# A change to a kernel

A Trainium2 kernel in Tile. Each change is traced through the code before it is run; then its result is given, and at the end why.

## The inputs

From the reference program:

~~~python
D_MODEL = 1024
BATCH = 1
SEQ = 4096
DEPTH = 1
DEC_BATCH = 8
DEC_SEQ = 8
PAST_LEN = 4096
PAGE_SIZE = 128
HEAD_DIM = 64
ATTN_HEADS = D_MODEL // 128
KV_HEADS = max(1, ATTN_HEADS // 4)
Q_PER_KV = ATTN_HEADS // KV_HEADS
ATTN_DIM = ATTN_HEADS * HEAD_DIM
KV_DIM = KV_HEADS * HEAD_DIM
WINDOW = 128
ATTN_BLOCK = WINDOW
MEM_HEADS = 4
MEM_DIM = MEM_HEADS * HEAD_DIM
N_MEM = 256
CONV_DIM = D_MODEL - ATTN_DIM - MEM_DIM
CONV_W = 3
CONV_BUF = CONV_W - 1
MIX_DIM = CONV_DIM + ATTN_DIM + MEM_DIM
IN_DIM = 4 * CONV_DIM + 2 * ATTN_DIM + 2 * KV_DIM + 2 * MEM_DIM
RMS_EPS = 1e-6
kernel_name = "hymba_conv_swa_sink_memxattn_step"
_drawn_inputs = setup_inputs
def setup_inputs(seed: int = 0) -> dict:
    key = jax.random.key(seed)
    ks = jax.random.split(key, 20)
    f32 = jnp.float32
    nrm = lambda k, shp, sc: jax.random.normal(k, shp, f32) * sc
    return {
        "x_prompt": nrm(ks[0], (BATCH, SEQ, D_MODEL), 1.0),
        "x_sample": nrm(ks[1], (DEC_BATCH, DEC_SEQ, D_MODEL), 1.0),
        "mem_prompt": nrm(ks[2], (BATCH, N_MEM, D_MODEL), 1.0),
        "cache_win_k": nrm(ks[3], (DEPTH, DEC_BATCH, WINDOW, KV_HEADS, HEAD_DIM), 1.0),
        "cache_win_v": nrm(ks[4], (DEPTH, DEC_BATCH, WINDOW, KV_HEADS, HEAD_DIM), 1.0),
        "state_conv": nrm(ks[5], (DEPTH, DEC_BATCH, CONV_BUF, CONV_DIM), 1.0),
        "cache_mem_k": nrm(ks[6], (DEPTH, DEC_BATCH, N_MEM, MEM_HEADS, HEAD_DIM), 1.0),
        "cache_mem_v": nrm(ks[7], (DEPTH, DEC_BATCH, N_MEM, MEM_HEADS, HEAD_DIM), 1.0),
        "norm_pre": 1.0 + nrm(ks[8], (DEPTH, D_MODEL), 0.05),
        "norm_post": 1.0 + nrm(ks[9], (DEPTH, D_MODEL), 0.05),
        "norm_mem": 1.0 + nrm(ks[10], (DEPTH, D_MODEL), 0.05),
        "w_in": nrm(ks[11], (DEPTH, D_MODEL, IN_DIM), D_MODEL ** -0.5),
        "conv_w": nrm(ks[12], (DEPTH, CONV_W, CONV_DIM), CONV_W ** -0.5),
        "attn_sinks": nrm(ks[13], (DEPTH, ATTN_HEADS), 0.5),
        "w_mem_kv": nrm(ks[14], (DEPTH, D_MODEL, 2 * MEM_DIM), D_MODEL ** -0.5),
        "w_out": nrm(ks[15], (DEPTH, MIX_DIM, D_MODEL), MIX_DIM ** -0.5),
    }
def setup_inputs(seed=0):
    import zlib
    import numpy as np
    out = dict(_drawn_inputs(seed))
    spreads = {}
    factors = {'attn_sinks': 8.0}
    for name, (base, spread) in spreads.items():
        noise = np.random.default_rng([zlib.crc32(name.encode()), seed]).standard_normal(out[name].shape)
        drawn = base * np.exp(spread * noise) if base else spread * noise
        out[name] = jnp.asarray(drawn.astype(out[name].dtype))
    for name, factor in factors.items():
        out[name] = (out[name] * factor).astype(out[name].dtype)
    return out
~~~

## The kernel

This version passes the check below. Parts that the changes do not touch are left out, as marked.

~~~python
from contextlib import ExitStack
import concourse.bass as bass
import concourse.tile as tile
from concourse import mybir
from concourse.masks import make_identity
from concourse._compat import with_exitstack
F32 = mybir.dt.float32
F32R = mybir.dt.float32r
U8 = mybir.dt.uint8
AF = mybir.ActivationFunctionType
ALU = mybir.AluOpType
AX = mybir.AxisListType
P = 128
D = 1024
KT = D // P
KH = KT // 2
HD = 64
NS = 64
NB = 8
NT = 4096 + NS
HW = 260
NBLK = NT // (2 * HW)
CT = 256
# ... lines 24 to 27 left out
PRODUCTS = (("A11", "B11"), ("A12", "B21"), ("S2", "T2"), ("S3", "T3"), ("S1", "T1"), ("S4", "B22"), ("A22", "T4"))
NP_ = len(PRODUCTS)
PHASES = (((8, 9), (14, 15), (16, 17), (12, 13)), ((0, 1), (2, 3), (4, 5), (6, 7)), ((10, 11), (18, 19), (20, 21)))
PLAIN_BLOCKS = 2
def f(ap):
    return ap.bitcast(F32)
@with_exitstack
def hybrid_layer(ctx: ExitStack, tc: tile.TileContext, a: dict):
    nc = tc.nc
    TE, V, S, G, DMA = nc.tensor, nc.vector, nc.scalar, nc.gpsimd, nc.sync
    const = ctx.enter_context(tc.tile_pool(name="const", bufs=1))
    tiny = ctx.enter_context(tc.tile_pool(name="tiny", bufs=3))
    gpre = const.tile([P, KT], F32, name="gpre")
    DMA.dma_start(gpre, a["gpre"])
# ... lines 42 to 44 left out
    G.memset(mhalf, -0.5)
    gmem = const.tile([P, KT], F32, name="gmem")
    convw = const.tile([P, 2, 3], F32, name="convw")
    zs = const.tile([P, 14, NS], F32, name="zs")
    mix_s = const.tile([P, 8, NS], F32, name="mix_s")
    rowd = [tc.dram_tile([2 * HW], F32, name=f"rowd{b}") for b in range(NBLK)]
    hd = [{o: tc.dram_tile([P, KH, HW], F32, name=f"hd{b}_{o}") for o in ("B12", *(o for _, o in PRODUCTS))}
          for b in range(NBLK)]
# ... lines 53 to 56 left out
    pa = ExitStack()
    wa = pa.enter_context(tc.tile_pool(name="wa", bufs=3 * NP_))
    wb_stack = ExitStack()
    wb = wb_stack.enter_context(tc.tile_pool(name="wb", bufs=NP_, side="right"))
    psa = ExitStack()
    hxp = pa.enter_context(tc.tile_pool(name="hx", bufs=6))
    hp = pa.enter_context(tc.tile_pool(name="hp", bufs=2))
    own = ExitStack()
    def open_phase(ph):
        nonlocal tp, zp, natp, pa2, pa1
        tp = own.enter_context(tc.tile_pool(name=f"t{ph}", bufs=(6, 9, 4)[ph]))
        if ph == 0:
            natp = own.enter_context(tc.tile_pool(name="nat", bufs=2))
        zp = own.enter_context(tc.tile_pool(name=f"z{ph}", bufs=(5, 7, 3)[ph]))
        if ph != 1:
            psa.close()
            pa2 = psa.enter_context(tc.tile_pool(name=f"pa{ph}", bufs=2, space=bass.MemoryType.PSUM))
            if ph == 2:
                pa1 = psa.enter_context(tc.tile_pool(name="pa1", bufs=1, space=bass.MemoryType.PSUM))
    tp = zp = natp = pa2 = pa1 = None
    def accumulator(i, w, name):
        if w == 2:
            return pa2.tile([P, 2, 512], F32, tag="xy"[i % 2], name=name, bufs=2 if pa1 is None else 1)
        return pa1.tile([P, 1, 512], F32, tag="xy"[i % 2], name=name)
    def z_tile(w, name):
        return zp.tile([P, w, 2, HW], F32, tag=f"z{w}", name=name)
    late = []
    def flush():
# ... lines 85 to 92 stand in the diff
        return (wa if qi < 3 else wb).tile([P, 2, 512], F32R, tag="w", name=name)
    def w_raw(pair, o):
        return a["w_in"][pair[int(o[1]) - 1]][:, 512 * (int(o[2]) - 1) : 512 * int(o[2])]
    def w_split(w, raw):
        S.copy(w[:, 0], raw)
        V.tensor_tensor(w[:, 1], raw, f(w[:, 0]), op=ALU.subtract)
    def w_load(ph, qi, o):
        pair = PHASES[ph][qi]
        raw = temp(f"wr{ph}_{qi}{o}")[:, :512]
        DMA.dma_start(raw, w_raw(pair, o) if o[0] == "A" else sd[pair][o])
        return raw
    def w_sums(pair, step, keep):
        t = sums_of.setdefault(pair, {})
        if step == 0:
            for o in ("A21", "A22", "A11", "A12"):
                t[o] = temp(f"ws{pair[0]}{o}")[:, :512]
                DMA.dma_start(t[o], w_raw(pair, o))
        elif step == 1:
            s1 = temp(f"ws{pair[0]}S1")[:, :512]
            V.tensor_tensor(s1, t["A21"], t["A22"], op=ALU.add)
            V.tensor_tensor(t["A22"], s1, t["A11"], op=ALU.subtract)
            keep("S2", t["A22"])
            V.tensor_tensor(t["A21"], t["A11"], t["A21"], op=ALU.subtract)
            keep("S3", t["A21"])
            keep("S1", s1)
        else:
            V.tensor_tensor(t["A12"], t["A12"], t["A22"], op=ALU.subtract)
            keep("S4", t["A12"])
    sums_of = {}
    def to_dram(pair):
        sd[pair] = {}
        def keep(o, t):
            sd[pair][o] = tc.dram_tile([P, 512], F32, name=f"sd{pair[0]}{o}")
            store(sd[pair][o], t)
        return keep
    def x_load(b, o):
        kh, g0 = int(o[1]) - 1, (2 * b + int(o[2]) - 1) * HW
        t = hxp.tile([P, KH, HW], F32, tag="hx", name=f"x{b}{o}")
        g = g0
        while g < g0 + HW:
            src, off, n = (a["xt0"], g, 320) if g < 320 else (a["xt"][(g - 320) // 384], (g - 320) % 384, 384)
            w = min(n - off, g0 + HW - g)
            DMA.dma_start(t[:, :, g - g0 : g - g0 + w], src[:, KH * kh : KH * kh + KH, off : off + w])
            g += w
        return t
# ... lines 138 to 152 stand in the diff
            return
        b, i = divmod(j, 5)
        if i == 0:
# ... lines 156 to 178 stand in the diff
        if o in ("T1", "T2"):
            ops[o] = hxp.tile([P, KH, HW], F32, tag="hx", name=f"x{ph}_{b}{o}")
            x, y = ("B12", "B11") if o == "T1" else ("B22", "T1")
        else:
            x, y = ("B22", "B12") if o == "T3" else ("B21", "T2")
            ops[o] = ops["B12"] if o == "T3" else ops["B21"]
        V.tensor_tensor(ops[o], ops[x], ops[y], op=ALU.subtract)
        if ph == 1:
            store(hd[b][o], ops[o])
    def split(src, name):
        hi = hp.tile([P, KH, HW], F32R, tag="hi", name=f"hi{name}")
        lo = hp.tile([P, KH, HW], F32R, tag="lo", name=f"lo{name}")
        S.copy(hi, src)
        V.tensor_tensor(lo, src, f(hi), op=ALU.subtract)
        return hi, lo
    def product(w, h, bank, first=True, last=True):
        i = 0
        for k in range(KH):
            ks = slice(k * P, (k + 1) * P)
            for l, r in ((w[:, 0, ks], h[0][:, k]), (w[:, 0, ks], h[1][:, k]), (w[:, 1, ks], h[0][:, k])):
                TE.matmul(bank[:, :HW], l, r, start=first and i == 0, stop=last and i == 3 * KH - 1)
                i += 1
    def evict(p, banks, z1, z2):
        c = banks[:, :, :HW]
        h = lambda z, half: z[:, :, half]
        add = lambda dst, other: V.tensor_tensor(dst, c, other, op=ALU.add)
        if p == 0:
            S.copy(h(z2, 1), c)
# ... lines 207 to 221 left out
    def tokens(b):
        return slice(2 * HW * b, 2 * HW * (b + 1))
    def finish_parts(b, z, idx, zsi):
        z = flat(z)
        if b == 0:
            S.copy(zs[:, zsi, :], z[:, :NS])
        if idx == 0 and b == NBLK - 1:
            kl = temp("kl")
            S.copy(kl[:, :P], z[:, 2 * HW - P :])
            store(a["o_kp"], kl[:, :P])
        hi = temp(f"zh{b}_{idx}")[:, : 2 * HW].bitcast(F32R)
        S.copy(hi, z)
        lo = (temp("kl_")[:, : 2 * HW] if idx == 0 else z).bitcast(F32R)
        V.tensor_tensor(lo, z, f(hi), op=ALU.subtract)
        store(f(qd[0, idx, :, tokens(b)]), f(hi))
        store(f(qd[1, idx, :, tokens(b)]), f(lo))
    def finish_v(b, z):
        t = temp(f"v{b}")[:, : 2 * HW]
        S.copy(t, flat(z))
        if b == 0:
            S.copy(zs[:, 5, :], t[:, :NS])
        if b == NBLK - 1:
            store(a["o_vp"], t[:, 2 * HW - P :])
        store(vd[:, tokens(b)], t)
    def finish_gate(b, z, idx, zsi):
        z = flat(z)
        th = temp(f"th{b}_{idx}")[:, : 2 * HW]
        S.activation(th, z, AF.Tanh, scale=0.5)
        V.scalar_tensor_tensor(th, th, 1.0, z, op0=ALU.add, op1=ALU.mult)
        if b == 0:
            S.copy(zs[:, zsi, :], th[:, :NS])
# ... lines 253 to 257 left out
        S.activation(th, zg, AF.Tanh, scale=0.5)
        V.scalar_tensor_tensor(zg, th, 1.0, zg, op0=ALU.add, op1=ALU.mult)
    def finish_conv(b, ct, zc, zh, zg, zb):
# ... lines 261 to 264 left out
        V.scalar_tensor_tensor(zg, zb, 0.5, zg, op0=ALU.mult, op1=ALU.mult)
# ... lines 266 to 278 left out
        if b == NBLK - 1:
            store(a["o_convp"][ct], ub_prev[ct])
        acc = temp(f"cacc{b}_{ct}")[:, :n]
        parts = [(ub, acc[:, ns:n], m, None)]
        if ns:
            parts.append((us, acc[:, :ns].rearrange("p (b t) -> p b t", b=NB), 8, 1))
        for u, dst, w, batched in parts:
            for i in range(3):
                src = u[:, :, i : i + w] if batched else u[:, i : i + w]
                if i == 0:
                    V.tensor_scalar(dst, src, convw[:, ct, 0:1], None, op0=ALU.mult)
                else:
                    V.scalar_tensor_tensor(dst, src, convw[:, ct, i : i + 1], dst, op0=ALU.mult, op1=ALU.add)
        V.tensor_tensor(acc, acc, zg, op=ALU.mult)
        store(md[ct, :, tokens(b)], acc)
        if ns:
            S.copy(mix_s[:, ct, :], acc[:, :ns])
    def finish(ph, b, zz, second):
        jobs = []
        for qi, pair in enumerate(PHASES[ph]):
            z, ct = zz[qi // 2][second][:, qi % 2], pair[second]
            if ct < 8:
                if not second and qi % 2:
                    jobs.append(lambda z=z, c=ct // 4: finish_conv_gate(b, c, z))
                elif second and qi % 2:
                    z1, z2 = zz[qi // 2]
                    zq = z1[:, 0], z2[:, 0], z1[:, 1], z2[:, 1]
                    jobs.append(lambda zq=zq, c=ct // 4: finish_conv(b, c, *zq))
            elif ct == 13:
                jobs.append(lambda z=z: finish_v(b, z))
            elif ct in (8, 9, 14, 15, 16, 17):
                idx, zsi = (ct - 6, ct + 4) if ct < 12 else (ct - 10, ct - 8)
                jobs.append(lambda z=z, idx=idx, zsi=zsi: finish_gate(b, z, idx, zsi))
            else:
                idx, zsi = (0, 4) if ct == 12 else (ct - 9, ct) if ct < 12 else (ct - 15, ct - 18)
                jobs.append(lambda z=z, idx=idx, zsi=zsi: finish_parts(b, z, idx, zsi))
        return jobs
    ws = {}
    hs = {}
    xs = {}
    steps = [(ph, b, p) for ph in range(3) for b in range(0 if ph else PLAIN_BLOCKS, NBLK) for p in range(NP_)]
    open_phase(0)
    def h_load(i):
        if i < len(steps) and steps[i][0] == 2:
            ph, b, p = steps[i]
            o = PRODUCTS[p][1]
            t = hxp.tile([P, KH, HW], F32, tag="hx", name=f"x{ph}_{b}{o}")
            DMA.dma_start(t, hd[b][o])
            xs.setdefault((ph, b), {})[o] = t
    def h_split(i):
        if i < len(steps):
            ph, b, p = steps[i]
            o = PRODUCTS[p][1]
            hs[i] = split(xs[ph, b][o], f"{ph}_{b}{o}")
    def x_of(ph, b, o):
        if ph == 0:
            t = x_load(b, o)
        else:
            t = hxp.tile([P, KH, HW], F32, tag="hx", name=f"x{ph}_{b}{o}")
            DMA.dma_start(t, hd[b][o])
        xs.setdefault((ph, b), {})[o] = t
    def x_gain(b, o):
        gain(xs[0, b][o], o)
    def x_scale(b, o):
        scale(xs[0, b][o], b, o)
    def x_ready(ph, b, o):
        if ph == 0:
            x_gain(b, o)
            x_scale(b, o)
    def next_block(ph, b, p):
        nph, nb = (ph, b + 1) if b + 1 < NBLK else (ph + 1, 0)
        load = lambda o: lambda: x_of(nph, nb, o)
        ready = lambda o: lambda: x_ready(nph, nb, o)
        jobs = []
        if nph < 2:
            jobs += {0: "B11", 3: "B21 B12", 4: "B22"} .get(p, "").split() if ph == 0 else \
                    {0: "B11", 3: "B21", 4: "B12", 5: "B22"}.get(p, "").split()
# ... lines 356 to 362 stand in the diff
            if p == 6:
                jobs.append(lambda: t_sum(nph, nb, "T1"))
        return jobs
    PLAIN = (("A21", "B11", "x"), ("A11", "B11", "y"), ("A22", "B21", "x"), ("A12", "B21", "y"),
# ... lines 367 to 373 stand in the diff
    def first_fill(o, q, raw=None):
        ws[0, q, o] = w_slot(q, f"w0_{q}{o}")
        w_split(ws[0, q, o], raw0.pop((q, o)) if raw is None else raw)
    def first_sums(q, k):
        def again(o):
            t, w = temp(f"wa{q}{o}")[:, :512], ws[0, q, o]
            V.tensor_tensor(t, f(w[:, 0]), f(w[:, 1]), op=ALU.add)
            return t
        if k == 0:
            t21, t22 = again("A21"), again("A22")
            s1 = kept[q, "S1"] = temp(f"wa{q}S1")[:, :512]
            V.tensor_tensor(s1, t21, t22, op=ALU.add)
            t11 = again("A11")
            V.tensor_tensor(t22, s1, t11, op=ALU.subtract)
            V.tensor_tensor(t21, t11, t21, op=ALU.subtract)
# ... lines 389 to 436 stand in the diff
                    banks[q // 2, tag] = accumulator("xy".index(tag), 2, f"c0_{b}_{q}_{s}")
                product(ws[0, q, wo_], h0[b, ho], banks[q // 2, tag][:, q % 2], not adds, adds)
# ... lines 439 to 464 stand in the diff
            first_w("A11", q)
# ... lines 466 to 471 stand in the diff
    third = {}
    def third_start():
        keep = right.enter_context(tc.tile_pool(name="memkv", bufs=1, side="right"))
        third["mk"] = keep.tile([P, 2, 4, 256], F32R, name="mk")
        third["mkv"] = keep.tile([P, 2, 512], F32, name="mkv")
        third["pre"] = pre_stack.enter_context(tc.tile_pool(name="pre", bufs=1, side="right"))
        third["mem"] = mem_stack.enter_context(tc.tile_pool(name="mem", bufs=3, side="right"))
        third["ps"] = psa.enter_context(tc.tile_pool(name="psm", bufs=2, space=bass.MemoryType.PSUM))
        DMA.dma_start(gmem, a["gmem"])
    def mem_load(k):
        xm = third["mem"].tile([P, 256], F32, tag="xm", name=f"xm{k}")
        DMA.dma_start(xm, a["memt"][:, k, :])
        wm = third["mem"].tile([P, 512], F32, tag="wm", name=f"wm{k}")
        DMA.dma_start(wm, a["wmem"][:, k, :])
        third[k] = xm, wm
    def mem_row_sums(i):
        m, c = divmod(i, 2)
        t = temp(f"mnat{i}")[:, :512]
        DMA.dma_start(t, a["mem_n"][m * P : (m + 1) * P, 512 * c : 512 * c + 512])
        S.activation(t, t, AF.Square, accum_out=mss[:, i : i + 1])
    def mem_rms():
        V.tensor_tensor(mss[:, 0:4:2], mss[:, 0:4:2], mss[:, 1:4:2], op=ALU.add)
        V.tensor_scalar(mss[:, 0:4:2], mss[:, 0:4:2], 1.0 / D, EPS, op0=ALU.mult, op1=ALU.add)
        G.tensor_tensor(mss[:, 0:4:2], mss[:, 0:4:2], mhalf[:, 0:2], op=ALU.pow)
    def mem_product(k):
        if k == 0:
            third["acc"] = [third["ps"].tile([P, 512], F32, tag="m", name=f"mem_acc{m}") for m in range(2)]
        xm, wm = third.pop(k)
        S.mul(xm, xm, gmem[:, k : k + 1])
        for m in range(2):
            TE.matmul(third["acc"][m], xm[:, m * P : (m + 1) * P], wm, start=k == 0, stop=k == KT - 1)
    def mem_out():
        for m in range(2):
            o = third["mkv"][:, m, :]
            V.tensor_scalar(o, third["acc"][m], mss[:, 2 * m : 2 * m + 1], None, op0=ALU.mult)
            store(a["o_memk"][m * P : (m + 1) * P, :], o[:, 0:256])
            store(a["o_memv"][m * P : (m + 1) * P, :], o[:, 256:512])
    def mem_keys():
# ... lines 510 to 514 left out
        for hh in range(2):
            src = t[hh * 64 : hh * 64 + 64].rearrange("p j m k -> p j (m k)")
            hi = mk[hh * 64 : hh * 64 + 64, 0, hh:4:2, :]
            for half in (hh, 1 - hh):
                r = slice(half * 64, half * 64 + 64)
                S.copy(mk[r, 0, hh:4:2, :], src)
                V.tensor_tensor(mk[r, 1, hh:4:2, :], src, f(hi), op=ALU.subtract)
    def third_jobs(b, p):
        n = NP_ * (b - 1) + p
        jobs = []
        if 0 <= n < KT:
            jobs.append(lambda: mem_load(n))
        if 2 <= n < KT + 2:
            jobs.append(lambda: mem_product(n - 2))
        if n in (3, 5, 7, 9):
            jobs.append(lambda: mem_row_sums((n - 3) // 2))
        if n == 10:
            jobs.append(mem_rms)
        if n == 11:
            jobs.append(mem_out)
        if n == 12:
            jobs.append(mem_keys)
        if n == 13:
            jobs.append(lambda: chunk_load(0))
        return jobs
    sums_at = {(0, 3 + i): pair for i, pair in enumerate(PHASES[1])}
    sums_at |= {(1, 1 + i): pair for i, pair in enumerate(PHASES[2])}
    sums_to = {pair: to_dram(pair) for pair in sums_at.values()}
    def input_projection():
        raws = {}
        for i, (ph, b, p) in enumerate(steps):
            if ph > 0 and b == 0 and p == 0:
# ... lines 547 to 552 stand in the diff
                open_phase(ph)
                if ph == 2:
                    third_start()
            quads = range(len(PHASES[ph]))
            flush()
# ... lines 558 to 571 stand in the diff
                    def load(q=q, o=o, nph=nph):
                        raws[q] = w_load(nph, q, o)
                    def fill(q=q, o=o, nph=nph):
                        ws[nph, q, o] = w_slot(q, f"w{nph}_{q}{o}")
                        w_split(ws[nph, q, o], raws.pop(q))
                    jobs.append(load)
                    pending.setdefault(i + 1, []).append(fill)
            if p == 0:
                zz[b] = [[None, None] for _ in quads[::2]]
            done = 0
            for q in quads:
                w = min(2, len(quads) - q // 2 * 2)
                if q % 2 == 0:
                    if p < 2:
                        zz[b][q // 2][1 - p] = z_tile(w, f"z{ph}_{b}_{q}_{1 - p}")
                    acc = accumulator(i, w, f"c{ph}_{b}_{q}_{p}")
                product(ws[ph, q, PRODUCTS[p][0]], hs[i], acc[:, q % 2])
                if q % 2 == w - 1:
                    evict(p, acc, *zz[b][q // 2])
                upto = len(jobs) * (q + 1) // len(quads)
                for fn in jobs[done:upto]:
# ... lines 593 to 601 stand in the diff
        nonlocal ps, fix, mixp, qp, pp, wor
        own.close()
        mem_stack.close()
        psa.close()
        pa.close()
        ps = ctx.enter_context(tc.tile_pool(name="ps", bufs=1, space=bass.MemoryType.PSUM))
        fix = ctx.enter_context(tc.tile_pool(name="fix", bufs=1))
        mixp = ctx.enter_context(tc.tile_pool(name="mixp", bufs=3))
        qp = att.enter_context(tc.tile_pool(name="qp", bufs=2))
        pp = att.enter_context(tc.tile_pool(name="pp", bufs=2))
        wor = pre_stack.enter_context(tc.tile_pool(name="wor", bufs=3, side="right"))
    ps = fix = mixp = qp = pp = wor = None
    att = ctx.enter_context(ExitStack())
    def psum(tag, name):
        return ps.tile([P, 512], F32, tag=tag, name=name, bufs={"z": 3, "s": 2, "t": 2}.get(tag, 1))
    class Pipe:
        def __init__(self):
            self.waiting, self.new, self.first, self.second, self.third = [], [], [], [], []
        def add(self, pair):
            left, right, both = pair
            self.waiting += [(left, None), (right, both)]
        def start(self):
# ... lines 624 to 626 left out
            for u, both in self.second:
                next(u, None)
                if both is not None:
                    self.third.append(both)
            self.first, self.new = self.new, []
            if self.waiting:
                self.new = [self.waiting.pop(0)]
# ... lines 634 to 637 left out
    def both_values(o, left, right):
        n = len(left)
        for i in range(n):
            for half, steps in enumerate((left, right)):
                v, p = steps[i]
                cs = slice(64 * half, 64 * half + 64)
                TE.matmul(o[cs], v[:, cs], p, start=i == 0, stop=i == n - 1, tile_position=(0, 64 * half))
    class Chunk:
        def __init__(self, c):
            self.c = c
            self.t0 = NS + CT * c
            self.ts = slice(self.t0, self.t0 + CT)
        def load_keys(self):
            c, t0 = self.c, self.t0
            self.kst = (qp if c else third["pre"]).tile([P, 4, P + CT], F32R, tag="k", name=f"kst{c}")
            lo = P if c == 0 else 0
            if c == 0:
                G.memset(f(self.kst[:, :, 0:P]), 0.0)
            for kvh in range(2):
                for half in range(2):
                    G.dma_start(self.kst[half * 64 : half * 64 + 64, 2 * kvh : 2 * kvh + 2, lo:],
                                  qd[:, 0, kvh * 64 : kvh * 64 + 64, t0 - P + lo : t0 + CT].rearrange("a p n -> p a n"))
            self.vT = (qp if c else third["pre"]).tile([P, CT], F32, tag="vT", name=f"vT{c}")
            DMA.dma_start(self.vT, vd[:, self.ts])
        def load_queries(self):
            self.q = (qp if self.c else third["pre"]).tile([P, 12, CT], F32R, tag="q", name=f"q{self.c}")
            for part in range(2):
                for hh in range(2):
                    half = hh if part == 0 else 1 - hh
                    G.dma_start(self.q[half * 64 : half * 64 + 64, hh::2, :],
                                  qd[part, 1:7, hh * 64 : hh * 64 + 64, self.ts].rearrange("j p n -> p j n"))
        def load_mix(self):
            self.mix = mixp.tile([P, KT, CT], F32, tag="mix", name=f"mix{self.c}")
            DMA.dma_start(self.mix, md[:, :, self.ts].rearrange("k p n -> p k n"))
        def values(self, vt_prev):
            self.vts = [vt_prev]
            for i in range(2):
# ... lines 675 to 677 left out
                S.copy(vt, t[:, 0:P])
# ... lines 679 to 691 left out
        def cross_unit(self, h, pts):
            c, nb = self.c, CT // P
# ... lines 694 to 715 left out
        def window_pair(self, i):
            steps = [[], []]
# ... lines 718 to 723 left out
        def window_unit(self, i, kvh, steps):
# ... lines 725 to 759 left out
            if not first:
                pv = pp.tile([P, 512], F32, tag="pv", name=f"wpv{b}_{kvh}", bufs=3)
                G.affine_select(pv.rearrange("p (h q) -> p h q", h=4), p3, pattern=[[0, 4], [-1, P]], compare_op=ALU.is_gt,
                                fill=0.0, base=0, channel_multiplier=1)
# ... lines 764 to 788 left out
    def sample_mem(sp, bh):
        nb = NB // 2
# ... lines 791 to 813 left out
        S.activation(p, s, AF.Exp, bias=nm[:, 0:1], scale=SCALE, accum_out=den[:, 0:1])
# ... lines 815 to 826 left out
        on = sp.tile([P, 256], F32, tag="on", name=f"smon{bh}")
# ... lines 828 to 833 left out
        for j in range(2):
            for hh in range(2):
                r = slice(hh * 64, hh * 64 + 64)
                c0 = (2 * j + hh) * 8
                V.scalar_tensor_tensor(mix_s[r, 2 + j, :].rearrange("p (b t) -> p b t", b=NB)[:, bs], t4[r, j, :, c0 : c0 + 8],
                                       0.5, zs[r, 12 + j, :].rearrange("p (b t) -> p b t", b=NB)[:, bs],
                                       op0=ALU.mult, op1=ALU.mult)
        yield
    def sample_window(sp):
        kc = sp.tile([P, NB, P], F32, name="skc")
        vc = sp.tile([P, NB, P], F32, name="svc")
        DMA.dma_start(kc, a["cwk"])
        DMA.dma_start(vc, a["cwv"])
        msk = sp.tile([P, 4, 192], U8, name="smask")
        neg = sp.tile([P, 4, 192], F32, name="sneg")
        DMA.dma_start(neg, a["smask"])
        scol = sp.tile([P, 2], F32, name="scol")
        DMA.dma_start(scol[:, 0:1], a["sinkcol"])
        qb = sp.tile([P, NB, 64], F32, name="sqw")
        G.memset(qb, 0.0)
        for j in range(4):
            for kvh in range(2):
                r = slice(kvh * 64, kvh * 64 + 64)
                c0 = (kvh * 4 + j) * 8
                G.tensor_copy(qb[r, :, c0 : c0 + 8], zs[r, j, :].rearrange("p (b t) -> p b t", b=NB))
        G.tensor_copy(msk, neg)
        G.memset(neg, NEG)
        V.tensor_scalar(scol[:, 1:2], scol[:, 0:1], -1.0, None, op0=ALU.mult)
# ... lines 862 to 865 left out
        for half in range(2):
            s = psum("s", f"sws{half}")
            s3 = s.rearrange("p (h k) -> p h k", h=2)
            for i in range(2):
                pr = 2 * half + i
# ... lines 871 to 875 left out
            S.copy(sm[:, 2 * half : 2 * half + 2, :], s3[:, :, 0:192])
        V.copy_predicated(sm, msk, neg)
        mx = tiny.tile([P, 4], F32, tag="mx", name="swmx")
        V.tensor_reduce(mx, sm, axis=AX.X, op=ALU.max)
        nm = tiny.tile([P, 4], F32, tag="nm", name="swnm")
        V.tensor_scalar(nm, mx, -SCALE, scol[:, 1:2], op0=ALU.mult, op1=ALU.min)
        es = tiny.tile([P, 4], F32, tag="es", name="swes")
        S.activation(es, nm, AF.Exp, bias=scol[:, 0:1])
        den = tiny.tile([P, 4], F32, tag="den", name="swden")
        for i in range(4):
            S.activation(sm[:, i, :], sm[:, i, :], AF.Exp, bias=nm[:, i : i + 1], scale=SCALE, accum_out=den[:, i : i + 1])
        V.tensor_tensor(den, den, es, op=ALU.add)
        rd = tiny.tile([P, 4], F32, tag="rd", name="swrd")
        V.reciprocal(rd, den)
        for i in range(4):
            V.tensor_scalar(sm[:, i, :], sm[:, i, :], rd[:, i : i + 1], None, op0=ALU.mult)
# ... lines 892 to 895 left out
        transpose_to(ptn.rearrange("p a b -> p (a b)"), [(sm[:, i, P:192], 64) for i in range(4)], "swt1")
        yield
        o = psum("pv", "swo")
        o3 = o.rearrange("p (b c) -> p b c", b=NB)
        for b in range(NB):
            c0 = (b % 2) * 64
            TE.matmul(o3[:, b, :], vc[:, b, :], pt[:, b // 2, c0 : c0 + 64], start=True, stop=False)
            TE.matmul(o3[:, b, :], vn, ptn[:, b // 2, c0 : c0 + 64], start=False, stop=True)
        for j in range(4):
            for kvh in range(2):
                r = slice(kvh * 64, kvh * 64 + 64)
                c0 = (kvh * 4 + j) * 8
# ... lines 908 to 915 stand in the diff
    sink = fix.tile([P, 8], F32, name="sink")
    nsink = fix.tile([P, 8], F32, name="nsink")
    wmask = fix.tile([P, 2, P], U8, name="wmask")
    negs = fix.tile([P, 2, P], F32, name="negs")
    gpost = fix.tile([P, D], F32, name="gpost")
    wo = [fix.tile([P, 2, D], F32R, name=f"wo{k}") for k in range(KT)]
    DMA.dma_start(sink, a["sinks"].partition_broadcast(P))
    wmf = wor.tile([P, 2, P], F32, tag="wr", name="wmf")
    DMA.dma_start(wmf, a["wmask"])
    G.tensor_copy(wmask, wmf)
    V.tensor_scalar(nsink, sink, -1.0, None, op0=ALU.mult)
    G.memset(negs, NEG)
# ... lines 928 to 930 left out
    for c in range(2):
        chunks[c].values(None if c == 0 else chunks[c - 1].vts[2])
        for pair in chunks[c].pairs():
            pipe.add(pair)
# ... lines 935 to 944 left out
    DMA.dma_start(gpost, a["gpost"].partition_broadcast(P))
    G.tensor_scalar(gpost, gpost, float(D) ** 0.5, None, op0=ALU.mult)
    pre_stack.close()
    yp = ctx.enter_context(tc.tile_pool(name="yp", bufs=2, side="right"))
    class Block:
        def __init__(self, b):
            self.b, self.m = b, NS if b == 32 else P
        def load(self):
            b, m = self.b, self.m
            self.xr = yp.tile([P, D], F32, tag="xr", name=f"xr{b}")
            DMA.dma_start(self.xr[:m], a["x_s"] if b == 32 else a["x_p"][b * P : (b + 1) * P, :])
        def split(self):
            b = self.b
            hi = yp.tile([P, KT, P], F32R, tag="mh", name=f"mh{b}")
            if b == 32:
                S.copy(hi[:, :, 0:NS], mix_s)
                V.tensor_tensor(hi[:, :, NS:P], mix_s, f(hi[:, :, 0:NS]), op=ALU.subtract)
                self.hl = [hi]
                return
            src = chunks[b // 2].mix[:, :, (b % 2) * P : (b % 2) * P + P]
            lo = yp.tile([P, KT, P], F32R, tag="ml", name=f"ml{b}")
            S.copy(hi, src)
            V.tensor_tensor(lo, src, f(hi), op=ALU.subtract)
            self.hl = [hi, lo]
        def run(self, last, start):
            b, m = self.b, self.m
            yn = yp.tile([P, D], F32, tag="yn", name=f"yn{b}", bufs=1)
            dst = a["o_ys"] if b == 32 else a["o_yp"][b * P : (b + 1) * P, :]
            st = tiny.tile([P, 4], F32, tag="ms", name=f"yst{b}")
            parts = [(0, 512), (512, 768), (768, D)] if last else [(0, 512), (512, D)]
            for p, (c0, c1) in enumerate(parts):
# ... lines 976 to 983 left out
                if m < P:
                    S.copy(yn[:m, c0:c1], acc[m : 2 * m])
                    V.tensor_tensor(acc[:m], acc[:m], yn[:m, c0:c1], op=ALU.add)
                end = last and p == 2
                if not end:
                    V.tensor_tensor(yn[:m, c0:c1], acc[:m], gpost[:m, c0:c1], op=ALU.mult)
                S.activation((psum("t", "sq") if end else acc)[:m, : c1 - c0], acc[:m], AF.Square, accum_out=st[:m, p : p + 1])
# ... lines 991 to 1014 left out
        for pair in chunks[c].pairs():
# ... lines 1016 to 1034 left out
        for _ in range(2):
# ... lines 1036 to 1042 left out
    for _ in window_parts:
# ... lines 1044 to 1051 left out
def _layout(np, i):
    x_p = i["x_prompt"][0]
    x_s = i["x_sample"].reshape(64, 1024)
# ... lines 1055 to 1069 left out
    pair = [np.concatenate([64 * j + cat(64), 64 * (j + 4) + cat(64)]) for j in range(4)]
# ... lines 1071 to 1074 left out
    rows = np.concatenate([cat(256), 768 + cat(256)] + [256 + q for q in pair])
# ... lines 1076 to 1094 left out
    row = np.arange(128)
    b2, t = row // 64, row % 8
    bad = np.ones((128, 4, 192), np.float32)
    for pr in range(4):
        bad[:, pr, :128] = np.arange(128)[None, :] <= t[:, None]
        nb, nt = np.arange(64) // 8, np.arange(64) % 8
# ... lines 1101 to 1115 left out
    for name, shape in _OUTS.items():
# ... lines 1117 to 1138 left out
~~~

## The check

Each version is built for the chip and then run in the instruction-level simulator with its race detector on. The run must end, and the outputs must be finite and agree with the reference within bounds. A version can fail by a data race, a semaphore race, a deadlock, NaN or inf, wrong values, a read of memory that it has not written, or a refusal by the build. The simulator fills memory that was never written with NaN and refuses most reads of bytes that still belong to an earlier tile. Tile gives a tile its slot at its first write; tiles of one tag take their slots in the order in which the code first writes them, while other ready work may be reordered; a deadlock over slots is found when the kernel is built.

## Change 1, to the kernel above

~~~diff
--- before.py
+++ after.py
@@ -85,8 +85,9 @@
         for fn in late:
             fn()
         late.clear()
+    store_queue = [G]
     def store(dst, src):
-        late.append(lambda: DMA.dma_start(dst, src))
+        late.append(lambda: store_queue[0].dma_start(dst, src))
     def temp(name):
         return tp.tile([P, 2 + 2 * HW], F32, tag="t", name=name)
     def w_slot(qi, name):
@@ -138,15 +139,16 @@
     RG = 104
     rows = []
     nat, sq = {}, [0]
+    row_loads, row_spreads = [], {}
     def row_load(j):
         if j < 5 * NBLK:
             g = RG * j - NS
             t = nat[j] = natp.tile([P, D], F32, tag="nat", name=f"nat{j}")
             if g < 0:
-                S.dma_start(t[:NS], a["x_s"])
-                S.dma_start(t[NS:RG], a["x_p"][: RG - NS, :])
+                DMA.dma_start(t[:NS], a["x_s"])
+                DMA.dma_start(t[NS:RG], a["x_p"][: RG - NS, :])
             else:
-                S.dma_start(t[:RG], a["x_p"][g : g + RG, :])
+                DMA.dma_start(t[:RG], a["x_p"][g : g + RG, :])
     def row_step():
         j = sq[0]
         if j == 5 * NBLK:
@@ -156,23 +158,37 @@
             nat["r"] = tiny.tile([P, 8], F32, tag="r", name=f"r{b}", bufs=2)
         r, t = nat["r"], nat.pop(j)
         S.activation(t[:RG], t[:RG], AF.Square, accum_out=r[:RG, i : i + 1])
-        row_load(j + 2)
+        row_loads.append(j + 2)
         sq[0] += 1
         if i == 4:
             G.tensor_scalar(r[:RG, 0:5], r[:RG, 0:5], 1.0 / D, EPS, op0=ALU.mult, op1=ALU.add)
             G.tensor_tensor(r[:RG, 0:5], r[:RG, 0:5], mhalf[:RG, 0:5], op=ALU.pow)
             G.dma_start(rowd[b].rearrange("(i p) -> p i", p=RG), r[:RG, 0:5])
+            row_spreads[b] = 2
+    def row_queue():
+        for j in row_loads:
+            row_load(j)
+        row_loads.clear()
+        for b in [b for b, n in row_spreads.items() if n == 1]:
             rows.append(natp.tile([P, 2 * HW], F32, tag="rb", name=f"rb{b}"))
-            G.dma_start(rows[b], rowd[b].partition_broadcast(P))
+            DMA.dma_start(rows[b], rowd[b].partition_broadcast(P))
+        for b in list(row_spreads):
+            row_spreads[b] -= 1
+            if row_spreads[b] == 0:
+                del row_spreads[b]
+    def gain_of(o, k):
+        kk = KH * (int(o[1]) - 1) + k
+        return gpre[:, kk : kk + 1]
     def gain(x, o):
         for k in range(KH):
-            kk = KH * (int(o[1]) - 1) + k
-            S.mul(x[:, k], x[:, k], gpre[:, kk : kk + 1])
-    def by_rows(dst, src, b, half):
-        rb = rows[b][:, HW * half : HW * half + HW].unsqueeze(1).to_broadcast(list(dst.shape))
-        V.tensor_tensor(dst, src, rb, op=ALU.mult)
+            S.mul(x[:, k], x[:, k], gain_of(o, k))
     def scale(x, b, o):
-        by_rows(x, x, b, int(o[2]) - 1)
+        rb = rows[b][:, HW * (int(o[2]) - 1) : HW * int(o[2])]
+        if b == 0:
+            for k in range(KH):
+                V.scalar_tensor_tensor(x[:, k], x[:, k], gain_of(o, k), rb, op0=ALU.mult, op1=ALU.mult)
+        else:
+            V.tensor_tensor(x, x, rb.unsqueeze(1).to_broadcast([P, KH, HW]), op=ALU.mult)
         store(hd[b][o], x)
     def t_sum(ph, b, o):
         ops = xs[ph, b]
@@ -356,7 +372,7 @@
             jobs = [load(o) for o in jobs]
         if p < 3:
             jobs.append(lambda: t_sum(ph, b, f"T{p + 2}"))
-        if ph == 0 and p < 5:
+        if ph == 0 and (1 <= p < 6 or (b, p) == (PLAIN_BLOCKS, 0)):
             jobs.append(row_step)
         if nph < 2:
             jobs += [ready(o) for o in {4: "B11", 5: "B21 B12", 6: "B22"}.get(p, "").split()]
@@ -367,7 +383,15 @@
              ("A21", "B12", "x"), ("A11", "B12", "y"), ("A22", "B22", "x"), ("A12", "B22", "y"))
     raw0, zz, pending, h0, kept = {}, {}, {}, {}, {}
     def x_split(b, o):
-        h0[b, o] = split(xs[0, b][o], f"0_{b}{o}")
+        x = xs[0, b][o]
+        if b > 0:
+            h0[b, o] = split(x, f"0_{b}{o}")
+            return
+        h0[b, o] = hi, lo = [hp.tile([P, KH, HW], F32R, tag=n, name=f"{n}0_{b}{o}") for n in ("hi", "lo")]
+        for k in range(KH):
+            g = gain_of(o, k)
+            S.mul(hi[:, k], x[:, k], g)
+            V.scalar_tensor_tensor(lo[:, k], x[:, k], g, f(hi[:, k]), op0=ALU.mult, op1=ALU.subtract)
     def first_w(o, *qs):
         for q in qs or range(4):
             raw0[q, o] = w_load(0, q, o)
@@ -389,48 +413,60 @@
             kept[q, "S2"], kept[q, "S3"] = t22, t21
         else:
             t12 = kept[q, "S4"] = again("A12")
-            V.tensor_tensor(t12, t12, kept[q, "S2"], op=ALU.subtract)
+            V.tensor_tensor(t12, t12, again("S2") if q == 3 else kept[q, "S2"], op=ALU.subtract)
     def first_fills(q, *os):
         for o in os:
             first_fill(o, q, kept[q, o])
-    def first_rows():
-        for q in range(2):
-            for z in zz[0][q]:
-                by_rows(z[:, :, 0], z[:, :, 0], 0, 0)
+    def z_rows(b, row):
+        def one(z):
+            z = z.rearrange("p a b n -> p a (b n)")
+            V.tensor_tensor(z, z, rows[b].unsqueeze(1).to_broadcast([P, 2, 2 * HW]), op=ALU.mult)
+        return [lambda z=zz[b][q][row]: one(z) for q in range(2)]
     def plain_jobs(b, s):
-        load = lambda b, *os: [lambda o=o: x_of(0, b, o) for o in os]
         gains = lambda b, *os: [lambda o=o: x_gain(b, o) for o in os]
         scales = lambda b, *os: [lambda o=o: x_scale(b, o) for o in os]
         parts = lambda b, o: [lambda: x_split(b, o)]
         fill = lambda o: [lambda q=q: first_fill(o, q) for q in range(4)]
         sums = lambda q, k: [lambda: first_sums(q, k)]
         fills = lambda q, *os: [lambda o=o: first_fills(q, o) for o in os]
+        done = lambda b, row: finish(0, b, zz[b], row)
         row = [row_step]
         return {
-            (0, 0): [*fill("A11"), *gains(0, "B21"), lambda: first_w("A22"), *parts(0, "B21")],
-            (0, 1): [*fill("A22"), *row, lambda: first_w("A12"), *load(0, "B12"), *row],
-            (0, 2): [*fill("A12"), *row, *load(0, "B22"), *gains(0, "B12")],
-            (0, 3): [*parts(0, "B12"), *row, *row],
-            (0, 4): [*sums(0, 0), *gains(0, "B22"), *row, *fills(0, "S2"), *load(1, "B11", "B21"), *fills(0, "S3")],
-            (0, 5): [*parts(0, "B22"), *row, *sums(0, 1), *fills(0, "S1"), *row, *fills(0, "S4"), *sums(1, 0)],
-            (0, 6): [*row, *gains(1, "B11"), *fills(1, "S2", "S3"), *row, *scales(0, "B11", "B21"), *sums(1, 1),
-                     *fills(1, "S1")],
-            (0, 7): [*parts(1, "B11"), lambda: first_rows(), *scales(0, "B12", "B22"), *load(1, "B12"), *gains(1, "B21"),
-                     *fills(1, "S4")],
-            (1, 0): [*load(1, "B22"), *row, *sums(2, 0)],
-            (1, 1): [*parts(1, "B21"), *gains(1, "B12"), *row, *fills(2, "S2", "S3"), *sums(2, 1), *fills(2, "S1")],
-            (1, 2): [*scales(1, "B12", "B11"), *row, *fills(2, "S4"), *gains(1, "B22")],
-            (1, 3): [*parts(1, "B12"), *row, *scales(1, "B21"), *load(2, "B11"), *row, *sums(3, 0)],
-            (1, 4): [*scales(1, "B22"), *load(2, "B21"), *row, *fills(3, "S2", "S3")],
-            (1, 5): [*parts(1, "B22"), *load(2, "B12"), *gains(2, "B11"), *row, *sums(3, 1), *fills(3, "S1")],
-            (1, 6): [*load(2, "B22"), *gains(2, "B21"), *scales(2, "B11"), *row, *scales(2, "B21"), *gains(2, "B12")],
-            (1, 7): [lambda: h_split(0), *scales(2, "B12"), lambda: t_sum(0, 2, "T1"), *row, *fills(3, "S4")],
-        }[b, s]
+            (0, 0): lambda: [*fill("A11"), *parts(0, "B21")],
+            (0, 1): lambda: fill("A22"),
+            (0, 2): lambda: [*fill("A12"), *parts(0, "B12"), *row],
+            (0, 3): lambda: [*sums(0, 0), *row, *sums(0, 1), *fills(0, "S2"), *row],
+            (0, 4): lambda: [*parts(0, "B22"), *fills(0, "S3", "S1"), *row, *fills(0, "S4"), *row],
+            (0, 5): lambda: [*sums(1, 0), *gains(1, "B11"), *sums(1, 1), *fills(1, "S2"), *row, *fills(1, "S3")],
+            (0, 6): lambda: [*parts(1, "B11"), *fills(1, "S1", "S4"), *row, *sums(3, 0), *gains(1, "B21")],
+            (0, 7): lambda: [*fills(3, "S2", "S3"), *row, *fills(3, "S1")],
+            (1, 0): lambda: [*parts(1, "B21"), *scales(0, "B11", "B21"), *row, *z_rows(0, 1), *row],
+            (1, 1): lambda: [*z_rows(0, 0), *done(0, 1), *row, *row],
+            (1, 2): lambda: [*scales(0, "B12", "B22"), *done(0, 0), *row, *gains(1, "B12"), *row],
+            (1, 3): lambda: [*parts(1, "B12"), *sums(2, 0), *gains(1, "B22"), *row],
+            (1, 4): lambda: [*sums(2, 1), *fills(2, "S2"), *scales(1, "B11"), *row, *scales(1, "B21")],
+            (1, 5): lambda: [*parts(1, "B22"), *gains(2, "B11"), *fills(2, "S3"), *row, *fills(2, "S1", "S4"), *gains(2, "B21")],
+            (1, 6): lambda: [*scales(1, "B12", "B22"), *row, *scales(2, "B11", "B21")],
+            (1, 7): lambda: [lambda: h_split(0), *gains(2, "B12"), *scales(2, "B12"), lambda: t_sum(0, 2, "T1"), *row,
+                             *gains(2, "B22"), *scales(2, "B22"), *z_rows(1, 1)],
+        }[b, s]()
+    def plain_loads(b, s):
+        for o in {(0, 0): ["A22"], (0, 1): ["A12"]}.get((b, s), ()):
+            first_w(o)
+        if (b, s) == (0, 0):
+            row_load(0)
+            row_load(1)
+        row_queue()
+        for nb, o in {(0, 1): [(0, "B12")], (0, 2): [(0, "B22")], (0, 4): [(1, "B11")], (0, 5): [(1, "B21")],
+                      (1, 2): [(1, "B12"), (1, "B22")], (1, 4): [(2, "B11"), (2, "B21")],
+                      (1, 6): [(2, "B12"), (2, "B22")]}.get((b, s), ()):
+            x_of(0, nb, o)
     def plain_block(b):
         banks, zz[b] = {}, [[None, None], [None, None]]
         for s, (wo_, ho, tag) in enumerate(PLAIN):
             flush()
-            jobs, done, adds = [*plain_jobs(b, s), *pending.pop((b, s), ())], 0, s % 4 > 1
+            plain_loads(b, s)
+            jobs, done, adds = plain_jobs(b, s), 0, s % 4 > 1
             row, half = 1 - s % 2, s // 4
             for q in range(4):
                 if q % 2 == 0 and not adds:
@@ -439,26 +475,19 @@
                 if adds and q % 2:
                     if half == 0:
                         zz[b][q // 2][row] = z_tile(2, f"z0_{b}_{q}_{row}")
-                    z, c = zz[b][q // 2][row][:, :, half], banks[q // 2, tag][:, :, :HW]
-                    if b == half:
-                        S.copy(z, c)
-                    else:
-                        by_rows(z, c, b, half)
+                    S.copy(zz[b][q // 2][row][:, :, half], banks[q // 2, tag][:, :, :HW])
                 upto = len(jobs) * (q + 1) // 4
                 for fn in jobs[done:upto]:
                     fn()
                 done = upto
-            if s >= 6:
-                at = (b, 7) if s == 6 else (1, 0) if b == 0 else 0
-                pending.setdefault(at, []).extend(finish(0, b, zz[b], row))
+    in_order = ExitStack()
+    in_order.enter_context(tc.manual_schedule(engines={mybir.EngineType.PE, mybir.EngineType.DVE, mybir.EngineType.SP,
+                                                       mybir.EngineType.Activation, mybir.EngineType.Pool}))
     x_of(0, 0, "B11")
     first_w("A21")
     first_w("A11", 0, 1)
     x_of(0, 0, "B21")
-    x_gain(0, "B11")
     x_split(0, "B11")
-    row_load(0)
-    row_load(1)
     for q in range(4):
         first_fill("A21", q)
         if q > 1:
@@ -466,6 +495,10 @@
     DMA.dma_start(convw, a["convw"])
     for b in range(PLAIN_BLOCKS):
         plain_block(b)
+    ends = finish(0, 1, zz[1], 1)
+    pending[0] = [*ends[:2], *z_rows(1, 0), *ends[2:]]
+    pending[1] = finish(0, 1, zz[1], 0)
+    pending[3] = [lambda: first_sums(3, 1), lambda: first_fills(3, "S4")]
     right = ctx.enter_context(ExitStack())
     pre_stack, mem_stack = ExitStack(), ExitStack()
     mss = const.tile([P, 4], F32, name="mss")
@@ -547,6 +580,8 @@
                 for fn in pending.pop(i, ()):
                     fn()
                 flush()
+                in_order.close()
+                store_queue[0] = DMA
                 own.close()
                 if ph == 2:
                     wb_stack.close()
@@ -558,14 +593,14 @@
             h_load(i + 3)
             h_split(i + 1)
             jobs = list(pending.pop(i, ()))
-            if i == 0:
-                jobs += [lambda: x_ready(0, b, "B22")]
+            if ph == 0:
+                row_queue()
             if ph < 2:
                 jobs += next_block(ph, b, p)
             if ph == 2:
                 jobs += third_jobs(b, p)
-            if (ph, b) in sums_at and p in (2, 4, 5):
-                jobs.append(lambda pair=sums_at[ph, b], k=(2, 4, 5).index(p): w_sums(pair, k, sums_to[pair]))
+            if (ph, b) in sums_at and p in (2, 3, 4):
+                jobs.append(lambda pair=sums_at[ph, b], k=p - 2: w_sums(pair, k, sums_to[pair]))
             if i > 0 and steps[i - 1][0] < 2 and steps[i - 1][1] == NBLK - 1:
                 nph, o = steps[i - 1][0] + 1, PRODUCTS[steps[i - 1][2]][0]
                 for q in range(len(PHASES[nph])):
@@ -593,9 +628,13 @@
                     fn()
                 done = upto
             if p >= 5:
-                pending.setdefault(i + 1, []).extend(finish(ph, b, zz[b], p - 5))
-        for fn in pending.pop(len(steps)):
-            fn()
+                ends = finish(ph, b, zz[b], p - 5)
+                now = 2 if ph == 0 and b < NBLK - 1 else len(ends)
+                pending.setdefault(i + 1, []).extend(ends[:now])
+                pending.setdefault(i + 2, []).extend(ends[now:])
+        for i in sorted(pending):
+            for fn in pending[i]:
+                fn()
         flush()
     chunks = {}
     def open_attention():
@@ -908,8 +947,8 @@
                 V.scalar_tensor_tensor(mix_s[r, 4 + j, :].rearrange("p (b t) -> p b t", b=NB), o3[r, :, c0 : c0 + 8], 0.5,
                                        zs[r, 6 + j, :].rearrange("p (b t) -> p b t", b=NB), op0=ALU.mult, op1=ALU.mult)
         DMA.dma_start(a["o_kn"], zs[:, 4:6, :])
-        DMA.dma_start(a["o_kc"], a["cwk_nat"])
-        DMA.dma_start(a["o_vc"], a["cwv_nat"])
+        tc.keep_in_program_order(DMA.dma_start(a["o_kc"], a["cwk_nat"]))
+        tc.keep_in_program_order(DMA.dma_start(a["o_vc"], a["cwv_nat"]))
         yield
     input_projection()
     open_attention()
~~~

### Trace

1. Hunks in order.
 - `store` goes through `store_queue[0]`, first G, later DMA.
 - Row loads (`nat`, 2 slots) move from the S queue to the DMA queue, are deferred to `row_queue`, and the `rb` tile (2 slots) is loaded two slots after its sums.
 - `gain_of` is new; `scale` for block 0 folds the gain in; `by_rows` goes.
 - `row_step` moves to p 1..5, plus (2,0).
 - `x_split` for block 0 multiplies the gain into `hi`/`lo`.
 - `first_sums(3,1)` rebuilds S2; `z_rows` scales whole z tiles.
 - Job table, `plain_loads`, plain copies out of PSUM.
 - `manual_schedule` over five engines, closed at phase 1.
 - `pending[0]`, `[1]`, `[3]`; the split `ends`; `w_sums` at p 2, 3, 4; `keep_in_program_order` on two DRAM copies.

2. With the engines in program order, the main question is whether some slot waits on an access that sits behind it. Row tiles first. `row_load(0)` and `(1)` come at (0,0). j=0 runs at (0,2), so tile 2 loads at (0,3), where j=1,2 run; 3 and 4 load at (0,4), where j=3,4 run. So `row_spreads[0] = 2` at (0,4), 1 after (0,5), and rb0 is loaded at (0,6). Its first reader is `scales(0, "B11", "B21")` at (1,0). Each `nat.pop(j)` finds its tile.

3. Middle and last rows. j=9 runs at (1,0), so rb1 loads at (1,2); its first reader is `scales(1, "B11")` at (1,4). j=14 runs at (1,3), so rb2 loads at (1,5), in rb0's slot, whose last reader is at (1,2); its first reader is at (1,6). j=19 runs at (2,0), so rb3 loads at (2,2), in rb1's slot, last read by `z_rows(1, 0)` in `pending[0]`. Blocks 2 to 5 then run five steps each, j=20..39; after that `if j == 5 * NBLK` returns (NBLK = 4160/520 = 8). `rows[b]` is appended in order.

4. `hx`, 6 slots. Block 0 takes 1..4 and block 1 takes 5 and 6 by (0,5). B12 and B22 of block 1 at (1,2) need B11 and B21 of block 0: scaled at (1,0), stored by the flush of (1,1). (1,4) needs what (1,2) scaled, stored at (1,3). (1,6) needs what (1,4) scaled, stored at (1,5). T1 at (1,7) needs B12 of block 1, scaled at (1,6), stored at that slot's flush. At (2,0) the next B11 and T2 take two tiles already finished with. In the steady state p3 takes the T2 and T3 slots, both split by p2, and p4 takes T1's, split at p3. Every predecessor is finished earlier in the text.

5. `hi`/`lo`, 2 slots each: splits at the start, (0,0), (0,2), (0,4), (0,6), (1,0), (1,3), (1,5), (1,7). The split at (0,2) replaces B11, whose products are s=0 and 1; (1,3) replaces B11 of block 1, products (1,0) and (1,1); (1,7) replaces B12, products (1,4) and (1,5). Each split also precedes its own product: B12 of block 1 at (1,3) for s=4.

6. Temps, 6 slots. At (0,0) four A11 raws are live and `first_w("A22")` adds four, so the last two DMAs on SP wait for the A11 fills that come later. Does that close a cycle? Those fills run on ACT and DVE and read raws loaded earlier on SP; nothing they need sits behind the waiting DMA. A12 at (0,1) waits likewise on the A22 fills. B12 of block 0 stands behind it on SP but is first needed at (0,2). No cycle.

7. Sums: `first_sums(q,0)` writes four temps and frees t11, and for q 0..2 k=1 adds one: at most four. S2 is filled only after k=1 for q 0..2. For q=3, S2 was filled at (0,7), and `again("S2") if q == 3` reads `ws[0, 3, "S2"]`, still resident at i=3. S4 of quad 3 is filled at i=3 and first used at p=5.

8. Weight slots. `wa` has 21: twelve A tiles, then 4+4 sums make 20, S2 of quad 2 at (1,4) is the 21st. S3, S1 and S4 at (1,5) need the three A21 tiles, whose last product is s=4 of block 1, just before. `wb` has 7: four A, S2, S3, S1; S4 comes at i=3 after A21 is finished with. Fits exactly.

9. z tiles, 5 slots of `z2`. Block 0 holds four. At (1,2) two more need one release: row 1 was finished by `done(0, 1)` at (1,1). At (1,3) row 0 was finished at (1,2). At i=0 block 1 holds four; the first new tile (q=1) takes the free slot, the second (q=3) needs `ends[:2]`. Nine jobs are listed, so 9*1//4 = 2 run after q=0: exactly those two. At i=1 six jobs give 1, 3, 4 by q=2, so both readers of `zz[1][0][0]` precede q=3. In later blocks `ends[:2]` at p6 frees one more, so p0 has two free.

10. Finish temps: (1,1) four, (1,2) five, i=0 four, i=1 five; steady p6 two, p0 1+2+2 = 5, p1 two; each is stored at the next flush. Block 7, p6 is tighter: ends take 3+3 = 6 temps and `w_load` wants four more. The loads wait on SP for stores traced only after the next step's fills, which themselves wait for the loads. Those stores are on G (`store_queue = [G]`), not behind SP, and need only the already issued ends. G can run them, so the ring opens. On the SP queue this would have closed.

11. Values. Block 0: `hi` = x·g, `lo` = x·g − hi; the row factor comes by `z_rows(0, ...)` before `done(0, ...)`; the later `scale` writes x·g·rb once, with no `x_gain` on block 0. Block 1: gain before the split, `scale` after it, then row on z. Block 2 gets gain and scale for all four before i=0, replacing the removed `x_ready` of B22. `z_rows(1, 1)` follows s=6; `z_rows(1, 0)` at i=0 precedes the row-0 finish at i=1. Broadcast shapes agree: [P,2,520] both sides.

12. PSUM: x and y, two tiles each of two banks, 8 banks; x at s=4 follows the copy of s=2. ACT and DVE operands are SBUF or one PSUM input: legal. `rowd` and `hd` are DRAM tiles, so Tile orders G's writes with SP's reads. Empty lists at `i + 2` are harmless to `sorted(pending)`. The `gain` read of `gpre` follows its load.

13. No fault follows from the printed lines. The riskiest access is the four phase-1 raws at block 7, p6, waiting on later stores; `store_queue = [G]` closes it. The remaining doubt is how `manual_schedule` and `keep_in_program_order` behave, on which the Trainium skill does not say, and a slot deadlock would be the first way to fail. The forecast is a pass.

Verdict before the run: it passes the check (chance of passing: 77 in 100).

### Result

The version passed the check. It also gave the right result on a Trainium2 chip.

## Why change 1 passed

A near version deadlocked:

~~~text
DeadlockException: Deadlock detected!
Tile nat9_839 (needed by I-840, InstDMACopy from kernel.py::151) is waiting for a slot of tag 'nat' of pool 'nat' (bufs=2); all of that tag's slots are held by nat7_692, nat8_771.
Tile w0_2S3_804 (needed by I-805, InstTensorCopy from kernel.py::98) is waiting for a slot of tag 'w' of pool 'wa' (bufs=21); all of that tag's slots are held by w0_0A11_246, w0_0A12_393, w0_0A21_203, w0_0A22_329, w0_0S1_574, w0_0S2_525, w0_0S3_571, w0_0S4_603, w0_1A11_261, w0_1A12_410, w0_1A21_206, w0_1A22_344, w0_1S1_725, w0_1S2_672, w0_1S3_689, w0_1S4_728, w0_2A11_277, w0_2A12_413, w0_2A21_209, w0_2A22_360, w0_2S2_801.
[cut]
~~~

From that version to this one (the hunks that bear on the fault; one other is left out):

~~~diff
--- before.py
+++ after.py
@@ -414,5 +414,5 @@
         else:
             t12 = kept[q, "S4"] = again("A12")
-            V.tensor_tensor(t12, t12, kept[q, "S2"], op=ALU.subtract)
+            V.tensor_tensor(t12, t12, again("S2") if q == 3 else kept[q, "S2"], op=ALU.subtract)
     def first_fills(q, *os):
         for o in os:
@@ -439,12 +439,12 @@
             (0, 4): lambda: [*parts(0, "B22"), *fills(0, "S3", "S1"), *row, *fills(0, "S4"), *row],
             (0, 5): lambda: [*sums(1, 0), *gains(1, "B11"), *sums(1, 1), *fills(1, "S2"), *row, *fills(1, "S3")],
-            (0, 6): lambda: [*parts(1, "B11"), *fills(1, "S1", "S4"), *row, *sums(2, 0), *gains(1, "B21")],
-            (0, 7): lambda: [*sums(2, 1), *fills(2, "S2", "S3", "S1"), *row, *fills(2, "S4")],
+            (0, 6): lambda: [*parts(1, "B11"), *fills(1, "S1", "S4"), *row, *sums(3, 0), *gains(1, "B21")],
+            (0, 7): lambda: [*fills(3, "S2", "S3"), *row, *fills(3, "S1")],
             (1, 0): lambda: [*parts(1, "B21"), *scales(0, "B11", "B21"), *row, *z_rows(0, 1), *row],
             (1, 1): lambda: [*z_rows(0, 0), *done(0, 1), *row, *row],
             (1, 2): lambda: [*scales(0, "B12", "B22"), *done(0, 0), *row, *gains(1, "B12"), *row],
-            (1, 3): lambda: [*parts(1, "B12"), *sums(3, 0), *gains(1, "B22"), *row],
-            (1, 4): lambda: [*sums(3, 1), *fills(3, "S2"), *scales(1, "B11"), *row, *scales(1, "B21"), *fills(3, "S3")],
-            (1, 5): lambda: [*parts(1, "B22"), *gains(2, "B11"), *fills(3, "S1"), *row, *fills(3, "S4"), *gains(2, "B21")],
+            (1, 3): lambda: [*parts(1, "B12"), *sums(2, 0), *gains(1, "B22"), *row],
+            (1, 4): lambda: [*sums(2, 1), *fills(2, "S2"), *scales(1, "B11"), *row, *scales(1, "B21")],
+            (1, 5): lambda: [*parts(1, "B22"), *gains(2, "B11"), *fills(2, "S3"), *row, *fills(2, "S1", "S4"), *gains(2, "B21")],
             (1, 6): lambda: [*scales(1, "B12", "B22"), *row, *scales(2, "B11", "B21")],
             (1, 7): lambda: [lambda: h_split(0), *gains(2, "B12"), *scales(2, "B12"), lambda: t_sum(0, 2, "T1"), *row,
@@ -496,6 +496,8 @@
     for b in range(PLAIN_BLOCKS):
         plain_block(b)
-    pending[0] = [*z_rows(1, 0), *finish(0, 1, zz[1], 1)]
+    ends = finish(0, 1, zz[1], 1)
+    pending[0] = [*ends[:2], *z_rows(1, 0), *ends[2:]]
     pending[1] = finish(0, 1, zz[1], 0)
+    pending[3] = [lambda: first_sums(3, 1), lambda: first_fills(3, "S4")]
     right = ctx.enter_context(ExitStack())
     pre_stack, mem_stack = ExitStack(), ExitStack()
~~~

The easiest break is a fill that needs a weight slot before any tile is released, with the engines held in program order. `wa` has `3 * NP_` = 21 slots for quads 0 to 2. Twelve A tiles and the eight sums of quads 0 and 1 make 20, so only one sum of quad 2 fits until an A tile is done. The first to be done is A21, whose last plain product is s=4 of block 1.

The near version filled quad 2's sums at (0, 7). Its message says just that: `w0_2S3_804` waits, and the 21 holders end with `w0_2S2_801`. The waiting instruction is the `S.copy` of `w_split`; the split of block 1's B12, which s=4 needs, stands later on the same engine. `nat9` most likely waits as a consequence, because the `row_step` that reads `nat7` follows those fills.

The passing version fills quad 3 there. `wb` has `NP_` = 7 slots: four A tiles, S2, S3 and S1. S4 would be the eighth, so it moves to `pending[3]`, where `again("S2")` spares a temp held until then. Quad 2's S2 comes at (1, 4) as tile 21; S3, S1 and S4 come at (1, 5), after the three A21 tiles. The message gives the 21 slots of `wa` and their holders; the seven of `wb` and the order of the reads come from the code.

The trace in hindsight. Step 8 decided it: 21 and 7 slots, with S3, S1 and S4 of quad 2 taking the three A21 slots. That is the boundary the near version crossed, though step 13 named another access as the riskiest.

Step 9 holds as written. `z_tile` is called under `if q % 2 == 0`, but a tile gets its slot at its first write, which is in `evict` under `if q % 2 == w - 1`, at q=1 and q=3. Before the write at q=3, six of the nine jobs have run at i=0 and four of the six at i=1.

The pass settles step 13's doubt about `manual_schedule` and `keep_in_program_order` for this code, and the temps of step 10.

To carry over. When a change fixes the engines' program order and moves fills earlier, count each pool tag's slots at every fill, and check that the last reader of the tile to be replaced, with all it needs, stands before that fill, or that it runs on another engine and nothing it needs sits behind the waiting fill.
